# A change to a kernel

A Trainium2 kernel in Tile. Each change is traced through the code before it is run; then its result is given, and at the end why.

## The inputs

From the reference program:

~~~python
D_MODEL = 1024
BATCH = 1
SEQ = 1024
DEPTH = 1
CHUNK = 64
D_MIX = D_MODEL
SSD_WIDTH = D_MIX // 2
ATTN_WIDTH = D_MIX - SSD_WIDTH
SSD_HEAD_DIM = 64
SSD_HEADS = SSD_WIDTH // SSD_HEAD_DIM
SSD_GROUPS = 2
SSD_HPG = SSD_HEADS // SSD_GROUPS
SSD_STATE = 128
SSD_CONV = 4
SSD_CHUNK = CHUNK
XBC_DIM = SSD_WIDTH + 2 * SSD_GROUPS * SSD_STATE
ATTN_HEAD_DIM = 64
ATTN_HEADS = ATTN_WIDTH // ATTN_HEAD_DIM
LEFT_CHUNKS = 8
BAND = (LEFT_CHUNKS + 1) * CHUNK
MAX_REL = 128
N_REL = 2 * MAX_REL + 1
FFN_DIM = 2816
FFN_CONV = 3
ADA_DIM = 6 * D_MODEL
IN_SIZES = (SSD_WIDTH, XBC_DIM, SSD_HEADS, ATTN_WIDTH, ATTN_WIDTH, ATTN_WIDTH)
IN_DIM = sum(IN_SIZES)
IN_SPLITS = [int(v) for v in np.cumsum(IN_SIZES)[:-1]]
EPS = 1e-6
kernel_name = "hymba_ssd_chunkattn_convffn_adaln"
_drawn_inputs = setup_inputs
def setup_inputs(seed: int = 0) -> dict:
    key = jax.random.key(seed)
    ks = jax.random.split(key, 24)
    f32 = jnp.float32
    nrm = lambda k, shape, sc: jax.random.normal(k, shape, f32) * sc
    u = jax.random.uniform(ks[10], (DEPTH, SSD_HEADS), f32)
    dt0 = jnp.exp(u * (jnp.log(0.1) - jnp.log(0.001)) + jnp.log(0.001))
    return {
        "x": nrm(ks[0], (BATCH, SEQ, D_MODEL), 1.0),
        "c": nrm(ks[1], (BATCH, D_MODEL), 1.0),
        "norm_mix_w": 1.0 + nrm(ks[2], (DEPTH, D_MODEL), 0.05),
        "w_ada": nrm(ks[3], (DEPTH, D_MODEL, ADA_DIM), 0.02),
        "b_ada": nrm(ks[4], (DEPTH, ADA_DIM), 0.02),
        "w_in": nrm(ks[5], (DEPTH, D_MODEL, IN_DIM), D_MODEL ** -0.5),
        "ssd_conv_w": nrm(ks[6], (DEPTH, SSD_CONV, XBC_DIM), SSD_CONV ** -0.5),
        "ssd_conv_b": nrm(ks[7], (DEPTH, XBC_DIM), 0.02),
        "dt_bias": dt0 + jnp.log(-jnp.expm1(-dt0)),
        "a_log": jnp.log(jax.random.uniform(ks[8], (DEPTH, SSD_HEADS), f32, 1.0, 16.0)),
        "d_skip": 1.0 + nrm(ks[9], (DEPTH, SSD_HEADS), 0.1),
        "ssd_norm_w": 1.0 + nrm(ks[11], (DEPTH, SSD_WIDTH), 0.05),
        "rel_bias": nrm(ks[12], (DEPTH, ATTN_HEADS, N_REL), 0.5),
        "w_out": nrm(ks[13], (DEPTH, D_MIX, D_MODEL), D_MIX ** -0.5),
        "norm_ffn_w": 1.0 + nrm(ks[14], (DEPTH, D_MODEL), 0.05),
        "w_up": nrm(ks[15], (DEPTH, D_MODEL, 2 * FFN_DIM), D_MODEL ** -0.5),
        "ffn_conv_w": nrm(ks[16], (DEPTH, FFN_CONV, 2 * FFN_DIM), FFN_CONV ** -0.5),
        "w_down": nrm(ks[17], (DEPTH, FFN_DIM, D_MODEL), FFN_DIM ** -0.5),
        "final_norm_w": 1.0 + nrm(ks[18], (D_MODEL,), 0.05),
    }
def setup_inputs(seed=0):
    import zlib
    import numpy as np
    out = dict(_drawn_inputs(seed))
    spreads = {}
    factors = {'norm_mix_w': 3.016,
     'ssd_conv_b': 7.607,
     'd_skip': 27.256,
     'ssd_norm_w': 4.061,
     'rel_bias': 3.727,
     'norm_ffn_w': 2.862}
    for name, (base, spread) in spreads.items():
        noise = np.random.default_rng([zlib.crc32(name.encode()), seed]).standard_normal(out[name].shape)
        drawn = base * np.exp(spread * noise) if base else spread * noise
        out[name] = __import__('jax').numpy.asarray(drawn.astype(out[name].dtype))
    for name, factor in factors.items():
        out[name] = (out[name] * factor).astype(out[name].dtype)
    return out
~~~

## The kernel

This version passes the check below. Parts that the changes do not touch are left out, as marked.

~~~python
from contextlib import ExitStack
import numpy as np
import concourse.bass as bass
import concourse.tile as tile
from concourse import mybir
from concourse.masks import make_identity
from concourse._compat import with_exitstack
F32 = mybir.dt.float32
F32R = mybir.dt.float32r
AF = mybir.ActivationFunctionType
ALU = mybir.AluOpType
PSUM = bass.MemoryType.PSUM
P = 128
D = 1024
S = 1024
KT = D // P
NT = S // P
# ... lines 18 to 29 left out
B_ADA, NMIX, NFFN, SNW, SCW, SCB, FCW, DTB, ALOG, DSK = (
    0, 48, 56, 64, 68, 100, 108, 240, 248, 256)
NPK = 264
SH_M, SC_M, G_M, SH_F, SC_F, G_F = (8 * i for i in range(6))
def f32(ap):
    return ap.bitcast(F32)
class InOrder:
    def __init__(self, tc, eng):
        self.tc, self.eng, self.on, self.last = tc, eng, False, None
    def __getattr__(self, name):
        op = getattr(self.eng, name)
        if not self.on:
            return op
        def issue(*a, **k):
            with self.tc.issue_after(self.last) if self.last else ExitStack():
                i = op(*a, **k)
            self.last = i.ins
# ... lines 47 to 49 left out
def tile_block(ctx: ExitStack, tc: tile.TileContext, x, crep, pk, w_ada, w_first, w_ft, w_z,
               w_out, w_up, w_down, bias, fnw, out, dbg=None):
    nc = tc.nc
    V, A, T = (InOrder(tc, e) for e in (nc.vector, nc.scalar, nc.tensor))
# ... lines 54 to 57 left out
    def mm3(ps, lh, ll, rh, rl, start, stop, more=False):
        T.matmul(ps, lh, rh, start=start, stop=False, skip_group_check=more)
        T.matmul(ps, lh, rl, start=False, stop=False, skip_group_check=more)
        T.matmul(ps, ll, rh, start=False, stop=stop, skip_group_check=more)
    def split(hi, lo, src, ehi, elo, scale=None):
        if scale is not None:
            A.activation(hi, src, AF.Copy, scale=scale)
            V.scalar_tensor_tensor(lo, src, scale, f32(hi), op0=ALU.mult, op1=ALU.subtract)
            return
        i = A.activation(hi, src, AF.Copy) if ehi is A else ehi.tensor_copy(hi, src)
        return i, elo.tensor_tensor(lo, src, f32(hi), ALU.subtract)
    const = ctx.enter_context(tc.tile_pool(name="const", bufs=1))
    rw = ctx.enter_context(tc.tile_pool(name="rw", bufs=1, reuse_waits="tile"))
    es_l = ExitStack()
    wu = es_l.enter_context(tc.tile_pool(name="wu", bufs=2, reuse_waits="tile"))
    dram = ctx.enter_context(tc.tile_pool(name="dram", bufs=1, space=bass.MemoryType.DRAM))
    pkt = const.tile([P, 272], F32, name="pkt")[:, 0:NPK]
# ... lines 75 to 77 left out
    ident = const.tile([P, P], F32, name="ident")
# ... lines 79 to 95 left out
    nc.sync.dma_start(pkt, pk)
    make_identity(nc, ident)
# ... lines 98 to 102 left out
    def mod_col(ft, t, at=None):
        nc.sync.dma_start(t, w_ada[ft])
        with tc.issue_after(at) if at else ExitStack():
            V.tensor_tensor_reduce(out=t, in0=t, in1=rowa, scale=1.0, scalar=0.0,
                                   op0=ALU.mult, op1=ALU.add, accum_out=modc[:, ft:ft + 1])
    def row_of(cols, dst, psp, tag, bufs, ones, tmp):
        for hh in range(2):
            t = tmp()
            ps = psp.tile([P, 512], F32, tag=tag, bufs=bufs, name="rowps")
            V.tensor_tensor(t.rearrange("p (a b) -> p a b", a=4),
                            ident.unsqueeze(1).to_broadcast([P, 4, P]),
                            cols[:, 4 * hh:4 * hh + 4].unsqueeze(2).to_broadcast([P, 4, P]), ALU.mult)
            T.matmul(ps, ones, t, start=True, stop=True)
            A.activation(dst[hh], ps, AF.Copy)
    wls = []
    def wu_pair(src, hieng, loeng):
# ... lines 119 to 121 left out
        if not wls:
            wls.append(wu.tile([P, 2, 1024], F32R, tag="w2", bufs=1, name="wl"))
        wl = wls[0][:, rawc[0] % 2, :]
        split(wh, wl, t, hieng, loeng)
# ... lines 126 to 148 left out
    V.tensor_scalar(rowb, rowa, 0.5, None, op0=ALU.mult)
    A.activation(rowa, rowb, AF.Tanh)
    V.scalar_tensor_tensor(rowa, rowa, 1.0, rowb, op0=ALU.add, op1=ALU.mult)
# ... lines 152 to 155 left out
    def mod_scale(dst, sc, nw, kt, n=1):
        t = stat(n)
        V.tensor_tensor(t, modc[:, sc + kt:sc + kt + n], pkt[:, B_ADA + sc + kt:B_ADA + sc + kt + n],
                        ALU.add)
        V.scalar_tensor_tensor(dst[:, kt:kt + n], t, 1.0, pkt[:, nw + kt:nw + kt + n],
                               op0=ALU.add, op1=ALU.mult)
    def mod_shift(dst, sh, kt, n=1):
        V.tensor_tensor(dst[:, kt:kt + n], modc[:, sh + kt:sh + kt + n],
                        pkt[:, B_ADA + sh + kt:B_ADA + sh + kt + n], ALU.add)
    V.tensor_scalar(pkt[:, SCW:FCW], pkt[:, SCW:FCW], 0.5, None, op0=ALU.mult)
    V.tensor_scalar(pkt[:, SNW:SCW], pkt[:, SNW:SCW], 512.0 ** 0.5, None, op0=ALU.mult)
    qk = {}
    vv = vp.tile([P, NT, 2, 2, 2, 64], F32R, name="v")
# ... lines 169 to 171 left out
    def evac_qkv(p, which, hh, ps, tmp, tps):
        d = qk[p]
        c = slice(hh * 512, hh * 512 + 512)
        rows = ((slice(0, 64), slice(64, 128)), (slice(64, 128), slice(0, 64)))
        if which == 0:
            for q, (r, o) in zip(d["q"], rows):
                split(q[r, c], q[o, c], ps[r, :], A, V, scale=0.125)
        elif which == 1:
            for kh, kl, (r, o) in zip(d["kh"], d["kl"], rows):
                split(kh[r, c], kl[r, c], ps[r, :], A, V)
                for k in (kh, kl):
                    nc.sync.dma_start(f32(k[o, c]), f32(k[r, c]))
        else:
            A.activation(tmp, ps, AF.Copy)
            for j in range(4):
                T.transpose(tps[:, j * P:(j + 1) * P], tmp[:, j * P:(j + 1) * P], ident)
            b = slice(4 * hh, 4 * hh + 4)
            tv = tps.rearrange("p (a h b) -> p a h b", a=4, h=2)
            split(d["v"][:, b, :, 0, :], d["v"][:, b, :, 1, :], tv, A, V)
    def norm_to(xt, dst, ms):
        A.activation(dst, xt, AF.Square, scale=1.0 / 32.0, accum_out=ms)
    def h_block(tps, a, b, kt, hi, lo, tmp):
        A.activation(tmp, tps, AF.Identity, scale=a[:, kt:kt + 1], bias=b[:, kt:kt + 1])
# ... lines 195 to 203 left out
    for st in range(NT):
        xts.append(qk_tile(F32))
    for p in (0, 1):
        new_pair(p)
    for st in range(4):
# ... lines 209 to 214 left out
        V.tensor_scalar(xts[st], xts[st], r, None, op0=ALU.mult)
    for st in range(4):
        norm1(st)
    adw = wu.tile([P, 2, 1024], F32, tag="w2", bufs=1, name="adat2")
    def first_qk(acc, n, hh, kts):
        w = slice(n * P, (n + 1) * P)
        for kt in kts:
            mm3(c4(acc), wsh[:, kt, w], ws_lo(kt)[:, w], *ht(hh, kt), kt == 0, kt == KT - 1)
    def first_v(vps, hh, kts):
        for b, ps in enumerate(vps):
            for kt in kts:
                h = T.on
                T.on, T.last = True, T.last if h else None
# ... lines 228 to 230 left out
                T.on = h
    def evac_v(vps, hh):
        for b, ps in enumerate(vps):
            st = 4 * hh + 2 * b
            o = vv[:, st:st + 2].rearrange("p j q h s d -> p (j q h) s d")
            split(o[:, :, 0, :], o[:, :, 1, :], ps.rearrange("p j (a d) -> p (j a) d", d=64), A, V)
    for hh in range(2):
# ... lines 238 to 244 left out
        for kt in range(KT):
            if hh == 0:
# ... lines 247 to 252 left out
                split(wsh[:, kt, :], ws_lo(kt), t, A, V)
                for st in range(4, NT):
# ... lines 255 to 259 left out
            for j in range(4):
                T.transpose(tps[:, j * P:(j + 1) * P], xts[4 * hh + j][:, kt * P:(kt + 1) * P], ident)
# ... lines 262 to 268 left out
        T.on, T.last = True, None
        if hh == 0:
# ... lines 271 to 277 left out
            A.activation(k1, accs[3], AF.Copy)
# ... lines 279 to 283 left out
        T.on = False
# ... lines 285 to 289 left out
    ya = yp.tile([P, NT, 512], F32, tag="y", name="ya")
# ... lines 291 to 296 left out
    def tp_tile():
        return ps1.tile([P, 512], F32, tag="tp", bufs=2, name="tp")
    def attn_scores(p, i, bt):
# ... lines 300 to 304 left out
        st = [s_tile(), s_tile()]
        for h in range(2):
            for pi, (a, w) in enumerate(parts):
                for ti, kn in enumerate(("kh", "kl")):
                    T.matmul(st[h][:, 512 * pi:512 * pi + w], d["q"][h][:, i * P:(i + 1) * P],
                             d[kn][h][:, j0 * P + a:j0 * P + a + w], start=ti == 0, stop=ti == 1)
        res = []
        for h in range(2):
# ... lines 313 to 320 left out
            V.tensor_tensor_reduce(out=dst, in0=src, in1=bsl, scale=-1.0, scalar=3e38,
                                   op0=ALU.add, op1=ALU.min, accum_out=nm)
            pv_ = pt_[:, 0:n]
            A.activation(pv_, pv_, AF.Exp, scale=-1.0, bias=nm, accum_out=rs)
            rr = stat()
            last_v[:] = [V.reciprocal(rr, rs).ins]
            G.tensor_scalar(pv_, pv_, rr, None, op0=ALU.mult)
            res.append(pt_)
        return res
    def attn_pv(p, u, h, p0, p1):
# ... lines 331 to 334 left out
        for j in range(lo1, i0 + 1):
            blocks.append((j, 0, 256))
        blocks.append((i1, 128, 128))
        if lo0 < lo1:
            blocks.append((lo0, 0, 128))
# ... lines 340 to 342 left out
        while done < nb:
            bank, used = [], 0
            while done + len(bank) < nb and used + blocks[done + len(bank)][2] <= 512:
                b = blocks[done + len(bank)]
                bank.append((b, used))
                used += b[2]
            tps = tp_tile()
            for (j, c0, n), o in bank:
                if c0 == 0:
                    T.transpose(tps[:, o:o + P], p0[:, (j - lo0) * P:(j - lo0 + 1) * P], ident)
                if c0 + n == 256:
                    o1 = o + P - c0
                    T.transpose(tps[:, o1:o1 + P], p1[:, (j - lo1) * P:(j - lo1 + 1) * P], ident)
# ... lines 356 to 358 left out
            split(hi, lo, tps[:, 0:used], A, V)
            for bi, ((j, c0, n), o) in enumerate(bank):
                g = done + bi
                w = d["v"][:, j, h, :, :].rearrange("p a b -> p (a b)")
                T.matmul(pv[:, c0:c0 + n], w, hi[:, o:o + n], start=g == 0, stop=False)
                T.matmul(pv[:, c0:c0 + n], w, lo[:, o:o + n], start=False, stop=g == nb - 1)
            done += len(bank)
        r = slice(64 * h, 64 * h + 64)
        tl = ptp.tile([64, 256], F32, tag="tl", bufs=2, name="tl")
        A.activation(tl, pv[64:128, :], AF.Copy)
# ... lines 369 to 371 left out
    last_v, early = [], {}
    mtq, todo = [], [m + kt for m in (G_M, SC_F, SH_F, G_F) for kt in range(KT)]
    def attention(p, extra=()):
        extra = dict(extra)
        bt = []
        for h in range(2):
# ... lines 378 to 381 left out
            bt.append(t)
        for u in range(4):
# ... lines 384 to 387 left out
            if p == 3:
                if u < 2:
                    early[4 + 2 * u] = wu_pair(w_ft[4 + 2 * u], A, G)
# ... lines 391 to 394 left out
    def gemm_ft(wh, wl, outs):
        for hh in range(2):
            for kt in range(KT):
                w = slice(kt * P, (kt + 1) * P)
                mm3(c4(outs[hh]), wh[:, w], wl[:, w], *ht(hh, kt), kt == 0, kt == KT - 1)
    def gemm_part(p, which):
# ... lines 401 to 405 left out
        for hh in range(2):
            tmp = tps = None
            if which == 2:
                tmp, tps = p_tile()[:, 0:512], tp_tile()
            evac_qkv(p, which, hh, outs[hh], tmp, tps)
    def conv_silu(ft, dst, th2):
        wh, wl = early.pop(ft) if ft in early else wu_pair(w_ft[ft], A, G)
        ps = s_tile()
        gemm_ft(wh, wl, [ps[:, 0:512], ps[:, 512:1024]])
        w = [pkt[:, SCW + 4 * ft + j:SCW + 4 * ft + j + 1] for j in range(4)]
        A.activation(dst, ps, AF.Identity, scale=w[3], bias=pkt[:, SCB + ft:SCB + ft + 1])
# ... lines 417 to 419 left out
        for hh in range(2):
            c = slice(hh * 512, hh * 512 + 512)
            th = th2()
            A.activation(th, dst[:, c], AF.Tanh)
            last = V.scalar_tensor_tensor(dst[:, c], th, 1.0, dst[:, c], op0=ALU.add, op1=ALU.mult)
        return last.ins
# ... lines 426 to 430 left out
            gemm_part(p + 1, w)
    mtq += [qk_tile(F32) for _ in range(6)][2:]
    attention(3)
    es_at.close()
    xsp = es_y.enter_context(tc.tile_pool(name="xsp", bufs=1, side="right", reuse_waits="tile"))
    xs = xsp.tile([P, NT, 512], F32, name="xs")
    x1 = (ya, xs)
    es_b = ExitStack()
    bcx = es_b.enter_context(tc.tile_pool(name="bcx", bufs=1, side="right", reuse_waits="tile"))
    bt_ = [bcx.tile([P, S], F32, name=f"bt{g}") for g in range(2)]
    ct_ = [bcx.tile([P, S], F32, name=f"ct{g}") for g in range(2)]
    thp = es_b.enter_context(tc.tile_pool(name="thp", bufs=1, side="right", reuse_waits="tile"))
    def th512():
        return thp.tile([P, 512], F32, tag="th", bufs=2, name="th")
    bcp = es_b.enter_context(tc.tile_pool(name="bcp", bufs=1, side="right", reuse_waits="tile"))
    zs = bcp.tile([P, NT, 520], F32, name="zs")
    sm = {n: bcp.tile([P, 64], F32, name="sm_" + n)
          for n in ("e", "t", "t2", "p", "dt")}
    sm["nx"], sm["adt"] = sm["p"], sm["e"]
    adh = bcp.tile([P, 64], F32R, name="adh")
    adl = bcp.tile([P, 64], F32R, name="adl")
    ex3 = bcp.tile([P, 192], F32, name="ex3")
    for i, n in enumerate(("ea", "de", "cd")):
        sm[n] = ex3[:, 64 * i:64 * i + 64]
    tle1 = bcp.tile([P, 2, P], F32, name="tle1")
    tle, ones = tle1[:, 0, :], tle1[:, 1, :]
    sgtr = bcp.tile([P, P], F32R, name="sgtr")
    na = bcp.tile([P, 16], F32, name="na")[:, 0:8]
    wos = bcp.tile([P, 3, D], F32, name="wos")
    es_t = ExitStack()
    es_g = ExitStack()
    gm1 = es_g.enter_context(tc.tile_pool(name="gmp", bufs=1, side="left")).tile([P, 512], F32, name="gm1")
    wosc, stc_, pin = [0], [0], []
    def stage():
        i, stc_[0] = (0, 1, 2, 3, 4, 0, 1, 4)[stc_[0]], stc_[0] + 1
        return wos[:, i, :] if i < 3 else raws[:, i - 3, :]
    def conv_mods(n, at):
        for _ in range(CMODS[n]):
            wosc[0] += 1
            mod_col(todo.pop(0), wos[:, wosc[0] % 3, :], at)
    for g in range(2):
        conv_mods(2 * g, conv_silu(4 + g, bt_[g], th512))
        conv_mods(2 * g + 1, conv_silu(6 + g, ct_[g], th512))
    sgt_ = th512()[:, 0:P]
    G.memset(ones, 1.0)
    G.affine_select(out=tle, in_=ones, compare_op=ALU.is_ge, fill=0.0, base=0,
                    pattern=[[1, P]], channel_multiplier=-1)
    G.affine_select(out=sgt_, in_=ones, compare_op=ALU.is_gt, fill=0.0, base=0,
                    pattern=[[-1, P]], channel_multiplier=1)
    V.tensor_copy(sgtr, sgt_)
    sgt = f32(sgtr)
    for ft in range(4):
        xt = bcp.tile([P, S], F32, tag="rm", bufs=2, name="xst")
        conv_mods(4 + ft, conv_silu(ft, xt, th512))
        for hh in range(2):
            tps = tp_tile()
            for j in range(4):
                T.transpose(tps[:, j * P:(j + 1) * P], xt[:, (4 * hh + j) * P:(4 * hh + j + 1) * P],
                            ident)
            A.activation(xs[:, 4 * hh:4 * hh + 4, ft * P:(ft + 1) * P],
                         tps.rearrange("p (a b) -> p a b", a=4), AF.Copy)
    halves = [slice(0, 512), slice(512, 1024)]
    order = [4, 5, 6, 7, 0, 1, 2, 3]
    ws = [[], []]
    def wout_load(dh, j):
        t = stage()
        for b in range(2):
            nc.sync.dma_start(t[:, b * 512:(b + 1) * 512], w_out[order[2 * j + b], :, halves[dh]])
        return t
    def wout_fold(t):
        tv = t.rearrange("p (a b) -> p a b", a=2)
        V.tensor_tensor(tv, tv, rowb[:, 0:512].unsqueeze(1).to_broadcast([P, 2, 512]), ALU.mult)
# ... lines 503 to 516 stand in the diff
    wzp = es_t.enter_context(tc.tile_pool(name="wzp", bufs=1, side="right", reuse_waits="tile"))
    def wz_weights(ch):
        ws = []
        for a in range(4):
            th_ = wzp.tile([P, 2, 288], F32R, tag="wzh", bufs=WZB, name="wzh")[:, :, 0:260]
            tl_ = wzp.tile([P, 2, 288], F32R, tag="wzl", bufs=WZB, name="wzl")[:, :, 0:260]
            t = raw_tile(520)
            nc.sync.dma_start(t, w_z[ch, :, a * 520:(a + 1) * 520])
# ... lines 525 to 531 stand in the diff
            ps = s_tile()[:, 0:260]
        for kt in range(KT):
# ... lines 534 to 539 stand in the diff
        V.scalar_tensor_tensor(zs[:, st, ch * 260:ch * 260 + nz], th[:, 0:nz], 1.0, ps[:, 0:nz],
                               op0=ALU.add, op1=ALU.mult)
# ... lines 542 to 547 stand in the diff
        V.scalar_tensor_tensor(c8(sm["nx"]), dtr, -1.0, dtr, op0=ALU.mult, op1=ALU.min)
        A.activation(sm["e"], sm["nx"], AF.Exp)
        A.activation(na, pkt[:, ALOG:ALOG + 8], AF.Exp)
        V.tensor_scalar(sm["t"], sm["e"], 2.0, None, op0=ALU.add)
        V.reciprocal(sm["t"], sm["t"])
        V.tensor_tensor(sm["t"], sm["t"], sm["e"], ALU.mult)
        V.tensor_tensor(sm["t2"], sm["t"], sm["t"], ALU.mult)
        V.tensor_scalar(sm["p"], sm["t2"], 1.0 / 15.0, None, op0=ALU.mult)
        for k in range(6, 0, -1):
            V.scalar_tensor_tensor(sm["p"], sm["p"], 1.0 / (2 * k + 1), sm["t2"], op0=ALU.add,
                                   op1=ALU.mult)
        V.scalar_tensor_tensor(sm["p"], sm["p"], 1.0, sm["t"], op0=ALU.add, op1=ALU.mult)
        V.tensor_scalar(c8(sm["t"]), dtr, 0.0, None, op0=ALU.max)
        V.scalar_tensor_tensor(sm["dt"], sm["p"], 2.0, sm["t"], op0=ALU.mult, op1=ALU.add)
# ... lines 562 to 568 stand in the diff
        A.activation(ex3, dps[:, 0:192], AF.Exp)
    def hb(n, c):
        return sm[n][:, c * 8:c * 8 + 8].unsqueeze(2).to_broadcast([P, 8, 64])
    def h8(ap):
        return ap.rearrange("p (h d) -> p h d", h=8)
    chain = []
    def pe(op, *a, **k):
        with tc.issue_after(chain[0]) if chain and chain[0] else ExitStack():
# ... lines 577 to 622 stand in the diff
    gbias = [pkt[:, B_ADA + o:B_ADA + o + 8] for o in (G_M, G_F)]
    V.tensor_tensor(gcol[:, 0:8], modc[:, G_M:G_M + 8], gbias[0], ALU.add)
    WORDER = [(0, 0), (0, 1), (1, 0), (1, 1), (0, 2), (0, 3), (1, 2), (1, 3)]
    wt = {}
    def wout_get(*slots):
        for j in slots:
            wt[j] = wout_load(*WORDER[j])
    for st in range(NT):
        z_tile(1, st, wz)
        if st == 0:
            row_of(gcol[:, 0:8], (rowb[:, 0:512], gm1), ps1, "tp", 2, ones, rm512)
            wout_get(0, 1, 4)
        if st == 2:
            V.tensor_tensor(gcol[:, 8:16], modc[:, G_F:G_F + 8], gbias[1], ALU.add)
            row_of(gcol[:, 8:16], [rowa[:, h] for h in halves], ps1, "tp", 2, ones, rm512)
        if st in (3, 4, 5):
            j = (0, 1, 4)[st - 3]
# ... lines 640 to 658 stand in the diff
    ps2b = es_p2b.enter_context(tc.tile_pool(name="ps2b", bufs=1, space=PSUM, side="left",
                                             reuse_waits="tile"))
    es_p2a = ExitStack()
    ps2a = es_p2a.enter_context(tc.tile_pool(name="ps2a", bufs=1, space=PSUM, side="right",
                                             reuse_waits="tile"))
    sp = es_b.enter_context(tc.tile_pool(name="sp", bufs=1, side="right", reuse_waits="tile"))
    state = [sp.tile([P, 512], F32, name=f"state{i}") for i in range(2)]
    def x_tile():
        return ps2b.tile([P, 512], F32, tag="x", bufs=PB[1], name="xps")
    def sg_tile():
        return ps2a.tile([P, 512], F32, tag="seg", bufs=PB[2], name="sg")
    def ssd_tile(name):
        return ps2a.tile([P, 512], F32, tag="ssd", bufs=PB[3], name=name)
    def ssd_y(c, xdt, xdd, cb, ms_):
        cs = slice(c * P, (c + 1) * P)
        prev, cur = state[c % 2], state[(c + 1) % 2]
        ydp = ssd_tile("ydp")
        for h in range(8):
            pe(T.matmul, ydp[:, h * 64:h * 64 + 64], ms_[h // 4][:, h % 4, :],
               xdt[:, h * 64:h * 64 + 64], start=True, stop=True)
        y = sp.tile([P, 512], F32, tag="yy", bufs=2, name="yy")
        G.tensor_tensor(h8(y), h8(xs[:, c, :]),
                        pkt[:, DSK:DSK + 8].unsqueeze(2).to_broadcast([P, 8, 64]), ALU.mult)
        t = sp.tile([P, 512], F32, tag="yt", bufs=2, name="yt")
        if c > 0:
            yop = ssd_tile("yop")
            for g in range(2):
                pe(T.matmul, yop[:, g * 256:g * 256 + 256], ct_[g][:, cs], prev[:, g * 256:g * 256 + 256],
                   start=True, stop=True)
        if c < NT - 1:
            stp = ssd_tile("stp")
            for g in range(2):
                pe(T.matmul, stp[:, g * 256:g * 256 + 256], cb[:, 2 + g, :],
                   xdd[:, g * 256:g * 256 + 256], start=True, stop=True)
            if c > 0:
                G.tensor_tensor(h8(cur), h8(prev), hb("cd", c), ALU.mult)
                V.tensor_tensor(cur, stp, cur, ALU.add)
            else:
                A.activation(cur, stp, AF.Copy)
        V.tensor_tensor(y, ydp, y, ALU.add)
        if c > 0:
            V.tensor_tensor(h8(t), h8(yop), hb("ea", c), ALU.mult)
            V.tensor_tensor(y, y, t, ALU.add)
        V.tensor_tensor(y, y, zs[:, c, 0:512], ALU.mult)
        ms = stat()
        A.activation(t, y, AF.Square, accum_out=ms)
        r = rstd(ms, 512.0 * EPS)
        A.activation(y, y, AF.Copy, scale=r)
        return y
    def ssd_turn(c, y):
        tps = x_tile()
        for j in range(4):
            pe(T.transpose, tps[:, j * P:(j + 1) * P], y[:, j * P:(j + 1) * P], ident)
        A.activation(xs[:, c, :], tps, AF.Copy)
    x1d = dram.tile([S, D], F32, name="x1d")
    gfd = dram.tile([P, D], F32, name="gfd")
    nc.sync.dma_start(gfd, rowa)
    NM = (KH + 1) // 2
    def kn(m):
        return min(2, KH - 2 * m)
    gd = {}
    for m in range(NM):
        for n, names in (("x", ("b11",)), ("y", ("t1", "t3")), ("z", ("t2", "t4", "b21", "b22"))):
            t = gd[n, m] = dram.tile([kn(m), P, len(names), 512], F32, name=f"g{n}{m}")
            for j, g in enumerate(names):
                gd[g, m] = t[:, :, j, :]
    mod_scale(affn, SC_F, NFFN, 0, KT)
    mod_shift(bffn, SH_F, 0, KT)
    xr_, yq, wps, xrs = {}, {}, {}, []
    def wout_rhs(st, part):
        if st < NT:
            y = yq[st, part] = wu.tile([P, 2, 4, P], F32R, tag="wh", name="yhl")
            split(y[:, 0], y[:, 1], x1[part][:, st, :].rearrange("p (a b) -> p a b", a=4), A, V)
    def wout_half(n, ks=slice(0, 8), fill=()):
        st, part = n // 2, n % 2
        if ks.start == 0:
            if part == 0:
                if not xrs:
                    xrs.append(wu.tile([P, 2, 2, 512], F32, tag="w2", bufs=1, name="xr"))
                xr_[st] = xrs[0][:, st % 2]
                nc.sync.dma_start(xr_[st].rearrange("p a b -> p (a b)"), x[st * P:(st + 1) * P, :])
                wps[st] = [ps2b.tile([P, 512], F32, tag="wo", bufs=PB[0], name="wops")
                           for _ in range(2)]
            for q in ((0,), (1, 2))[n] if n < 2 else (n + 1,):
                wout_rhs(q // 2, q % 2)
        y = yq[st, part]
        for dh, k in [(dh, k) for dh in range(2) for k in range(4)][ks]:
            w = ws[dh][4 * part + k]
            ps = wps[st][dh]
            f, l = part == 0 and k == 0, part == 1 and k == 3
            pe(T.matmul, ps, y[:, 0, k, :], w[0], start=f, stop=False)
            pe(T.matmul, ps, y[:, 0, k, :], w[1], start=False, stop=False)
            pe(T.matmul, ps, y[:, 1, k, :], w[0], start=False, stop=l)
        if part == 1 and ks.stop == 8:
            wout_row(st, *fill)
    def wout_row(st, mid=(), end=()):
        xr = xr_.pop(st)
        m = [stat(), stat()]
        for dh in range(2):
            src = wps[st][dh]
            if dh:
                src = x1[dh][:, st, :]
                V.tensor_tensor(src, wps[st][dh], gm1, ALU.mult)
            V.tensor_tensor(xr[:, dh, :], src, xr[:, dh, :], ALU.add)
            nc.scalar.dma_start(x1d[st * P:(st + 1) * P, halves[dh]], xr[:, dh, :])
            A.activation(x1[dh][:, st, :], xr[:, dh, :], AF.Square, scale=1.0 / 32.0, accum_out=m[dh])
        for fn in mid:
            fn()
        scale_[:] = [(st, xr, rstd2(m))]
        for fn in end:
            fn()
        if not chain:
            row_scale()
    scale_ = []
    def row_scale(at=None):
        for st, xr, r in scale_:
            for dh in range(2):
                with tc.issue_after(at) if at else ExitStack():
                    if st == NT - 1 and dh == 1:
                        V.tensor_scalar(x1[dh][:, st, :], xr[:, dh, :], r, None, op0=ALU.mult)
                    else:
                        A.activation(x1[dh][:, st, :], xr[:, dh, :], AF.Copy, scale=r)
        scale_[:] = []
    def rstd2(m):
        ms, r = stat(), stat()
        V.scalar_tensor_tensor(ms, m[0], EPS, m[1], op0=ALU.add, op1=ALU.add)
# ... lines 785 to 798 stand in the diff
            wout_half(c)
    ssd_turn(*turn)
    chain[:] = []
    row_scale()
    es_b.close()
    es_p2a.close()
    es_h = ExitStack()
    hc1 = es_h.enter_context(tc.tile_pool(name="hc1", bufs=1, side="right", reuse_waits="tile"))
    hp = es_h.enter_context(tc.tile_pool(name="hp", bufs=1, side="right", reuse_waits="tile"))
    hca = es_h.enter_context(tc.tile_pool(name="hca", bufs=1, side="right", reuse_waits="tile"))
    hq = es_h.enter_context(tc.tile_pool(name="hq", bufs=1, side="right", reuse_waits="tile"))
    es_f = ExitStack()
    ps3 = es_f.enter_context(tc.tile_pool(name="ps3", bufs=1, space=PSUM, side="right",
                                          reuse_waits="tile"))
    hb_, hr = {}, {}
    def h_new(pool, n):
        hb_[n] = [pool.tile([P, 4, 512], F32R, tag=n + p, name=n + p) for p in "hl"]
    def h_raw(sts):
        g, half = len(sts), sts[0] // 4
        for k0 in range(0, KT, 4 // g):
            tps = x_tile()
            for a in range(4 // g):
                kt = k0 + a
                for i, st in enumerate(sts):
                    o = (a * g + i) * P
                    T.transpose(tps[:, o:o + P], x1[kt // 4][:, st, kt % 4 * P:(kt % 4 + 1) * P], ident)
            for a in range(4 // g):
                kt = k0 + a
                n = (("b11", "b12"), ("b21", "b22"))[kt // 4][half]
                o = hr[n][:, kt % 4, sts[0] % 4 * P:(sts[0] % 4 + g) * P]
                i_, sc, bs = tps[:, a * g * P:(a + 1) * g * P], affn[:, kt:kt + 1], bffn[:, kt:kt + 1]
                if kt >= 4 and sts == (NT - 1,):
                    V.tensor_scalar(o, i_, sc, bs, op0=ALU.mult, op1=ALU.add)
                else:
                    A.activation(o, i_, AF.Identity, scale=sc, bias=bs)
    def h_split(n, src, j=slice(0, 4), c=slice(0, 512)):
        split(hb_[n][0][:, j, c], hb_[n][1][:, j, c], hr[src][:, j, c], A, V)
    def a_tile():
        return hp.tile([P, 2, S], F32, tag="a", bufs=2, name="a")
    rc = [0]
    HOMES = ((rw, "w0"), (rw, "w1"), (wu, "w2"), (hq, "r12"), (hq, "r22"))
    FIRST, AGAIN = (0, 1, 2, 0, 1, 3, 4), (2, 0, 1, 3, 4)
    def ring():
        n, rc[0] = rc[0], rc[0] + 1
        i = FIRST[n] if n < 7 else AGAIN[(n - 7) % 5]
        pool, tag = HOMES[i]
        return pool.tile([P, 2, 2, 512], F32R, tag=tag, bufs=1, name="w")
    cgc, cgt = [0], []
    def c_tile(n):
        if n == "v":
            return wu.tile([P, S], F32, tag="wh", name="cv")
        if not cgt:
            cgt.append(hca.tile([P, 2, S], F32, tag="cg", name="cg"))
        cgc[0] += 1
        return cgt[0][:, cgc[0] % 2, :]
    def wsplit(src, n=2):
        w = ring()[:, :, 0:n, :]
        last_split[:] = split(w[:, 0], w[:, 1], src, A, V)
        return w
    last_split = []
    PRODS = dict(P1=(0, "b11", "X"), P2=(1, "b21", "X"), Q4=(2, "t4", "Y"), Q5=(4, "t1", "Z"),
                 Q6=(5, "t2", "Y"), Q7=(6, "t3", "Y"), P3=(7, "b22", "Z"))
    class Unit:
        def __init__(self, i):
            self.i, self.b, self.ps, self.w, self.done = i, (ya, xs)[i // KH], {}, {}, set()
            nc.sync.dma_start(self.b[:, 0, :], w_up[i, :, 0, :])
            nc.sync.dma_start(self.b[:, 1:4, :], w_up[i, :, 1:4, :])
        def sums(self, rows=(4, 5, 6, 7)):
            b = self.b
            for o, i0, i1 in ((4, 2, 3), (5, 4, 0), (6, 0, 3), (7, 5, 1)):
                if o not in rows:
                    continue
                V.tensor_tensor(b[:, o, :], b[:, i0, :], b[:, i1, :], ALU.add)
# ... lines 872 to 875 left out
        def product(self, p):
# ... lines 877 to 881 left out
            for kt in range(4):
                c = slice(kt * P, (kt + 1) * P)
# ... lines 884 to 886 left out
        def post(self, p, ps):
            if p == "P1":
                self.v = c_tile("v")
                A.activation(self.v[:, 0:512], ps, AF.Copy)
# ... lines 891 to 894 left out
            elif p == "P2":
                if "Q6" not in self.done:
                    self.g = c_tile("g")
                A.activation(self.g[:, 0:512], ps, AF.Copy)
# ... lines 899 to 909 left out
        def conv(self, s, c):
            a = self.a[:, s, :]
            w = [pkt[:, FCW + 6 * self.i + 3 * s + j:FCW + 6 * self.i + 3 * s + j + 1] for j in range(3)]
            A.activation(a, c, AF.Copy, scale=w[2])
# ... lines 914 to 947 left out
    for sts in ((0, 1), (2, 3)):
        h_raw(sts)
        c = slice(sts[0] * P, sts[-1] * P + P)
        for n in ("b11", "b21"):
            h_split(n, n, c=c)
        for n in (0, 1):
            wout_half(8 + sts[0] + n)
# ... lines 955 to 958 left out
    sums(slice(0, 256))
    for n in (12, 13):
        wout_half(n)
    T.on = True
    wout_half(14)
# ... lines 964 to 967 left out
    V.on = A.on = True
    h_raw((6,))
    sums(slice(256, 384))
    u0, u1 = units
    row = lambda u, o: (lambda: u.sums((o,)))
    wout_half(15, fill=([row(u0, 4), row(u1, 4)], [row(u0, 5)]))
# ... lines 974 to 978 left out
    c = slice(384, 512)
# ... lines 980 to 991 left out
    def h_last(n, src):
        for j in range(2):
            h_split(n, src, slice(2 * j, 2 * j + 2))
# ... lines 995 to 1013 left out
    def prep_s4(units):
        w = ring()
        for j, u in enumerate(units):
            split(w[:, 0, j, :], w[:, 1, j, :], u.b[:, 7, :], A, V)
# ... lines 1018 to 1020 left out
    V.on = A.on = T.on = False
# ... lines 1022 to 1028 left out
    bufs = {}
# ... lines 1030 to 1043 left out
    def load(key, m):
# ... lines 1045 to 1059 left out
        with tc.issue_after(last_load[0]) if last_load else ExitStack():
            i = nc.sync.dma_start(t, src.rearrange("k p c -> p k c"))
        last_load[:] = [i.ins]
# ... lines 1063 to 1077 left out
    def down_first():
        loads(("a11", "b11"), range(NM - 1))
        loads(("a11",), (NM - 1,))
        pre = []
        for m in range(2):
            a, b = res["a11", m], take("b11", m)
            pre.append((wsplit(a), wsplit(b)))
            los.append(last_split[1].ins)
        return pre
    for q in range(KH):
# ... lines 1088 to 1091 left out
        order = ("Q7", "Q4", "P3") if q == 0 else ("P1", "Q6", "Q5", "Q7", "P2", "Q4", "P3")
        for n, p in enumerate(order):
            for u in units:
                if p not in u.w and p != "P3":
                    u.prep(p, order[n + 1])
            if p == "P3" and q:
                prep_s4(units)
            if p == "P3" and q == KH - 1:
                pre = down_first()
            with tc.issue_after(los[0]) if los else ExitStack():
# ... lines 1102 to 1121 left out
    def add(o, a, b):
        with tc.issue_after(los[max(0, len(los) - 3)]):
# ... lines 1124 to 1140 left out
    def split_pair(p, m):
        ab = [wsplit(t, kn(m)) for t in operands(p, m)]
        los.append(last_split[1].ins)
        pump()
        return ab
    def step(ps, ab, k, sts):
        a, b = (t[:, :, k % 2, :] for t in ab)
        for st in sts:
            c = slice(st * P, (st + 1) * P)
            mm3(ps[st], b[:, 0, c], b[:, 1, c], a[:, 0, :], a[:, 1, :], k == 0, k == KH - 1)
    def product(p, ps, ready=(), tail=False, between=None):
        last = []
        for m in RM:
            ab = ready[m] if m < len(ready) else split_pair(p, m)
            if between:
                between(m)
            for k in range(2 * m, 2 * m + kn(m)):
                if tail and m >= NM - 2:
                    last.append((ab, k))
                else:
                    step(ps, ab, k, R4)
        return last
# ... lines 1163 to 1165 left out
    def gate(t, st, dh):
        V.tensor_tensor(t, t, gf[:, halves[dh]], ALU.mult)
        x = xt_()
        with tc.issue_after(last_load[0]):
            nc.sync.dma_start(x, x1d[st * P:(st + 1) * P, halves[dh]])
        V.tensor_tensor(t, t, x, ALU.add)
    def final(st, lo, hi):
        t = fins[st % 3]
        m = [stat(), stat()]
        for dh, src in enumerate((lo, hi)):
            A.activation(t[:, halves[dh]], src, AF.Square, scale=1.0 / 32.0, accum_out=m[dh])
# ... lines 1177 to 1183 left out
    with tc.issue_after(last_split[0].ins), tc.issue_after(last_split[1].ins):
# ... lines 1185 to 1190 left out
    def late(m):
        if m == 3:
            with tc.issue_after(last_split[0].ins), tc.issue_after(last_split[1].ins):
# ... lines 1194 to 1201 left out
    product("P1", X, pre, between=late)
    p1, u2 = (rows([c_tile(n), c_tile(n)]) for n in "gv")
    for st in R4:
        A.activation(p1[st], X[st], AF.Copy)
    X = banks("e")
    product("Q5", X)
    for st in R4:
        A.activation(q5[st], X[st], AF.Copy)
    X = banks("d")
    product("Q6", X)
    for st in R4:
        V.tensor_tensor(u2[st], p1[st], X[st], sub)
    for st in R4:
# ... lines 1215 to 1218 left out
    for st in R4:
        V.tensor_tensor(u3[st], X[st], u2[st], sub)
    for st in R4:
        V.tensor_tensor(u2[st], u2[st], q5[st], ALU.add)
        V.tensor_tensor(q5[st], u3[st], q5[st], sub)
    for st in R4:
# ... lines 1225 to 1228 left out
    for st in R4:
        V.tensor_tensor(u3[st], u3[st], X[st], ALU.add)
    for st in R4:
# ... lines 1232 to 1234 left out
    W = banks("d")
    last = product("P2", W, tail=True)
    for st in R4:
        V.tensor_tensor(u2[st], u2[st], Z[st], ALU.add)
    for st in R4:
        gate(u2[st], 4 + st, 0)
        final(4 + st, u2[st], q5[st])
    for st in R4:
        for ab, k in last:
# ... lines 1244 to 1253 left out
def _layout(i):
    a = {k: np.asarray(v) for k, v in i.items()}
    w_in = a["w_in"][0]
    cols = lambda v, n: v.reshape(n, P).T
# ... lines 1258 to 1270 left out
    wz = np.concatenate([w_in[:, 0:512], w_in[:, 1536:1544]], axis=1)
    w_z = wz.reshape(KT, P, 2, 260).transpose(2, 1, 0, 3).reshape(2, P, KT * 260)
# ... lines 1273 to 1276 left out
    arrs = dict(
        x=a["x"][0], crep=np.broadcast_to(a["c"], (P, D)), pk=pk,
        w_ada=a["w_ada"][0].T.reshape(48, P, D), w_first=w_first, w_ft=w_ft, w_z=w_z,
# ... lines 1280 to 1282 left out
def kernel(**inputs):
# ... lines 1284 to 1288 left out
    for name, v in _layout(inputs).items():
        arrays[f"in_{name}_dram"] = v
        args.append(nc.dram_tensor(f"in_{name}_dram", v.shape, mybir.dt.from_np(v.dtype),
# ... lines 1292 to 1297 left out
~~~

## The check

Each version is built for the chip and then run in the instruction-level simulator with its race detector on. The run must end, and the outputs must be finite and agree with the reference within bounds. A version can fail by a data race, a semaphore race, a deadlock, NaN or inf, wrong values, a read of memory that it has not written, or a refusal by the build. The simulator fills memory that was never written with NaN and refuses most reads of bytes that still belong to an earlier tile. Tile gives a tile its slot at its first write; tiles of one tag take their slots in the order in which the code first writes them, while other ready work may be reordered; a deadlock over slots is found when the kernel is built.

## Change 1, to the kernel above

~~~diff
--- before.py
+++ after.py
@@ -503,14 +503,13 @@
     def wout_split(slot, t):
         dh, j = WORDER[slot]
         h, l = (n[slot // 4][:, slot % 4].rearrange("p a b -> p (a b)") for n in (hth, htl))
-        with tc.issue_after(pin[0]), tc.issue_after(pin[1]):
-            if j < 2:
-                split(h, l, t, A, V)
-            else:
-                for b in range(2):
-                    c = slice(512 * b, 512 * b + 512)
-                    k = SNW + order[2 * j + b]
-                    split(h[:, c], l[:, c], t[:, c], A, V, scale=pkt[:, k:k + 1])
+        if j < 2:
+            split(h, l, t, A, V)
+        else:
+            for b in range(2):
+                c = slice(512 * b, 512 * b + 512)
+                k = SNW + order[2 * j + b]
+                split(h[:, c], l[:, c], t[:, c], A, V, scale=pkt[:, k:k + 1])
         ws[dh] += [(h[:, k:k + 512], l[:, k:k + 512]) for k in (0, 512)]
     def rm512():
         return bcp.tile([P, S], F32, tag="rm", bufs=2, name="gt")[:, 0:512]
@@ -525,7 +524,7 @@
             split(th_, tl_, t.rearrange("p (a b) -> p a b", a=2), A, V, scale=0.5)
             ws.append((th_, tl_))
         return ws
-    def z_tile(ch, st, wz):
+    def z_mm(ch, st, wz):
         if st % 4 > 1:
             ps = psv.tile([P, 512], F32, tag=("acc", "pv")[st % 4 - 2], bufs=1, name="zps")[:, 0:260]
         else:
@@ -534,6 +533,8 @@
             mm3(ps, hth[st // 4][:, st % 4, kt, :], htl[st // 4][:, st % 4, kt, :],
                 wz[kt // 2][0][:, kt % 2, :],
                 wz[kt // 2][1][:, kt % 2, :], kt == 0, kt == KT - 1)
+        return ps
+    def z_evac(ch, st, ps):
         nz = 260
         th = wzp.tile([P, 272], F32, tag="zt", bufs=1, name="zt")
         A.activation(th[:, 0:nz], ps[:, 0:nz], AF.Tanh)
@@ -542,6 +543,8 @@
         if ch == 1:
             V.scalar_tensor_tensor(zs[:, st, 512:520], ps[:, 252:260], 2.0,
                                    pkt[:, DTB:DTB + 8], op0=ALU.mult, op1=ALU.add)
+    def z_tile(ch, st, wz):
+        z_evac(ch, st, z_mm(ch, st, wz))
     def dt_prep():
         dtr = zs[:, :, 512:520]
         c8 = lambda t: t.rearrange("p (c h) -> p c h", c=8)
@@ -562,7 +565,8 @@
         V.scalar_tensor_tensor(sm["adt"].rearrange("p (c h) -> p c h", c=8),
                                sm["dt"].rearrange("p (c h) -> p c h", c=8), -1.0,
                                na.unsqueeze(1).to_broadcast([P, 8, 8]), op0=ALU.mult, op1=ALU.mult)
-        pin[:] = [i.ins for i in split(adh, adl, sm["adt"], A, V)]
+        split(adh, adl, sm["adt"], A, V)
+    def dt_sums():
         dps = tp_tile()
         for i, m in enumerate((tle, sgt, ones)):
             T.matmul(dps[:, 64 * i:64 * i + 64], m, sm["adt"], start=True, stop=True)
@@ -577,46 +581,57 @@
             i = op(*a, **k)
         if chain:
             chain[0] = i.ins
-    def ssd_pre(c, xp_, sgp_, between=None):
-        cs = slice(c * P, (c + 1) * P)
+    def pre_x(c):
         xdt = bcp.tile([P, 512], F32, tag="xdt", bufs=2, name="xdt")
         xdd = bcp.tile([P, 512], F32, tag="xdd", bufs=2, name="xdd")
         V.tensor_tensor(h8(xdt), h8(xs[:, c, :]), hb("dt", c), ALU.mult)
         G.tensor_tensor(h8(xdd), h8(xdt), hb("de", c), ALU.mult)
+        return xdt, xdd
+    def pre_rm(c, g):
+        rm = bcp.tile([P, 2, 4, P], F32R, tag="rm", bufs=2, name="rm")
+        hs = slice(c * 8 + 4 * g, c * 8 + 4 * g + 4)
+        for h in range(4):
+            A.activation(rm[:, 0, h, :], tle, AF.Copy, scale=f32(adh)[:, hs.start + h:hs.start + h + 1])
+        if g == 0:
+            V.tensor_tensor(rm[:, 1], tle.unsqueeze(1).to_broadcast([P, 4, P]),
+                            f32(adl)[:, hs].unsqueeze(2).to_broadcast([P, 4, P]), ALU.mult)
+        else:
+            for h in range(4):
+                A.activation(rm[:, 1, h, :], tle, AF.Copy,
+                             scale=f32(adl)[:, hs.start + h:hs.start + h + 1])
+        return rm
+    def pre_sg(rm, sg):
+        for i in range(2):
+            pe(T.matmul, sg, sgtr, rm[:, i].rearrange("p h l -> p (h l)"), start=i == 0, stop=i == 1)
+        return sg
+    def pre_cb(c, cbp):
+        cs = slice(c * P, (c + 1) * P)
+        for i in range(2):
+            pe(T.matmul, cbp[:, i * P:(i + 1) * P], bt_[i][:, cs], ct_[i][:, cs],
+               start=True, stop=True)
+        for i in range(2):
+            pe(T.transpose, cbp[:, (2 + i) * P:(3 + i) * P], bt_[i][:, cs], ident)
+        cb = bcp.tile([P, 4, P], F32, tag="cb", bufs=1, name="cb")
+        V.tensor_tensor(cb.rearrange("p (a b) l -> p a b l", a=2),
+                        cbp.rearrange("p (a b l) -> p a b l", a=2, b=2),
+                        tle1.unsqueeze(2).to_broadcast([P, 2, 2, P]), ALU.mult)
+        return cb
+    def pre_m(g, sg, cb):
+        m = th512().rearrange("p (h l) -> p h l", h=4)
+        pin1 = A.activation(m, sg.rearrange("p (h l) -> p h l", h=4), AF.Exp)
+        pin2 = V.tensor_tensor(m, m, cb[:, g:g + 1, :].to_broadcast([P, 4, P]), ALU.mult)
+        pin[:] = [pin1.ins, pin2.ins]
+        return m
+    def ssd_pre(c, xp_, sgp_, between=None, early=None):
+        xdt, xdd = early["x"] if early else pre_x(c)
         ms_ = []
         for g in range(2):
-            rm = bcp.tile([P, 2, 4, P], F32R, tag="rm", bufs=2, name="rm")
-            hs = slice(c * 8 + 4 * g, c * 8 + 4 * g + 4)
-            for h in range(4):
-                A.activation(rm[:, 0, h, :], tle, AF.Copy, scale=f32(adh)[:, hs.start + h:hs.start + h + 1])
+            sg = pre_sg(early[g] if early else pre_rm(c, g), sgp_())
             if g == 0:
-                V.tensor_tensor(rm[:, 1], tle.unsqueeze(1).to_broadcast([P, 4, P]),
-                                f32(adl)[:, hs].unsqueeze(2).to_broadcast([P, 4, P]), ALU.mult)
-            else:
-                for h in range(4):
-                    A.activation(rm[:, 1, h, :], tle, AF.Copy,
-                                 scale=f32(adl)[:, hs.start + h:hs.start + h + 1])
-            sg = sgp_()
-            for i in range(2):
-                pe(T.matmul, sg, sgtr, rm[:, i].rearrange("p h l -> p (h l)"), start=i == 0, stop=i == 1)
-            if g == 0:
-                cbp = xp_()
-                for i in range(2):
-                    pe(T.matmul, cbp[:, i * P:(i + 1) * P], bt_[i][:, cs], ct_[i][:, cs],
-                       start=True, stop=True)
-                for i in range(2):
-                    pe(T.transpose, cbp[:, (2 + i) * P:(3 + i) * P], bt_[i][:, cs], ident)
-                cb = bcp.tile([P, 4, P], F32, tag="cb", bufs=1, name="cb")
-                V.tensor_tensor(cb.rearrange("p (a b) l -> p a b l", a=2),
-                                cbp.rearrange("p (a b l) -> p a b l", a=2, b=2),
-                                tle1.unsqueeze(2).to_broadcast([P, 2, 2, P]), ALU.mult)
+                cb = pre_cb(c, xp_())
                 if between:
                     between()
-            m = th512().rearrange("p (h l) -> p h l", h=4)
-            pin1 = A.activation(m, sg.rearrange("p (h l) -> p h l", h=4), AF.Exp)
-            pin2 = V.tensor_tensor(m, m, cb[:, g:g + 1, :].to_broadcast([P, 4, P]), ALU.mult)
-            ms_.append(m)
-        pin[:] = [pin1.ins, pin2.ins]
+            ms_.append(pre_m(g, sg, cb))
         return xdt, xdd, cb, ms_
     wz = wz_weights(1)
     gcol = const.tile([P, 16], F32, name="gcol")
@@ -640,19 +655,45 @@
             wout_fold(wt[j])
     wz = wz_weights(0)
     wout_get(5, 2)
-    for st in range(NT):
-        z_tile(0, st, wz)
-        if st == 0:
-            wout_fold(wt[5])
-            dt_prep()
-        if st == 3:
-            for j in (0, 1, 2):
-                wout_split(j, wt[j])
-            wout_get(3, 6, 7)
-            pre0 = ssd_pre(0, tp_tile, tp_tile)
-            wout_split(3, wt[3])
-        if st >= 4:
-            wout_split(st, wt[st])
+    V.on = A.on = T.on = True
+    V.last = A.last = T.last = None
+    zp = z_mm(0, 0, wz)
+    dt_prep()
+    z_evac(0, 0, zp)
+    wout_fold(wt[5])
+    zp = z_mm(0, 1, wz)
+    r0 = pre_rm(0, 0)
+    dt_sums()
+    x0 = pre_x(0)
+    z_evac(0, 1, zp)
+    wout_split(0, wt[0])
+    zp = z_mm(0, 2, wz)
+    r1 = pre_rm(0, 1)
+    g0 = pre_sg(r0, tp_tile())
+    z_evac(0, 2, zp)
+    zp = z_mm(0, 3, wz)
+    cb = pre_cb(0, tp_tile())
+    m0 = pre_m(0, g0, cb)
+    wout_split(1, wt[1])
+    z_evac(0, 3, zp)
+    zp = z_mm(0, 4, wz)
+    g1 = pre_sg(r1, tp_tile())
+    wout_split(2, wt[2])
+    wout_get(3, 6, 7)
+    m1 = pre_m(1, g1, cb)
+    pre0 = *x0, cb, [m0, m1]
+    z_evac(0, 4, zp)
+    zp = z_mm(0, 5, wz)
+    pre1 = {g: pre_rm(1, g) for g in range(2)}
+    pre1["x"] = pre_x(1)
+    z_evac(0, 5, zp)
+    zp = z_mm(0, 6, wz)
+    wout_split(3, wt[3])
+    wout_split(4, wt[4])
+    z_evac(0, 6, zp)
+    zp = z_mm(0, 7, wz)
+    wout_split(5, wt[5])
+    z_evac(0, 7, zp)
     es_t.close()
     es_p1.close()
     es_p2b = ExitStack()
@@ -785,14 +826,20 @@
         G.tensor_tensor(r, ms, mhalf[:, 0:1], ALU.pow)
         return r
     pre, turn = pre0, None
-    chain[:] = [None]
+    T.on = False
+    chain[:] = [T.last]
     for c in range(NT):
         y = ssd_y(c, *pre)
+        if c == 0:
+            wout_split(6, wt[6])
+            wout_split(7, wt[7])
+            V.on = A.on = False
         if turn:
             ssd_turn(*turn)
         turn = (c, y)
         if c < NT - 1:
-            pre = ssd_pre(c + 1, x_tile, sg_tile, lambda: wout_half(c, slice(0, 3)))
+            pre = ssd_pre(c + 1, x_tile, sg_tile, lambda: wout_half(c, slice(0, 3)),
+                          pre1 if c == 0 else None)
             row_scale(pin[0])
             wout_half(c, slice(3, 8))
         else:
~~~

### Trace

1. Hunks in order.
   - `wout_split` loses the two `issue_after(pin[..])` scopes. It touches `hth`, `htl`, `wt[slot]` and `ws`.
   - `z_tile` becomes `z_mm` (PSUM tags `acc`, `pv` or an `s_tile`) and `z_evac` (tag `zt`, buffer `zs`).
   - `dt_prep` stops after the split into `adh`/`adl` and no longer sets `pin`. `dt_sums` takes the `tp` bank and writes `ex3`.
   - `ssd_pre` is cut into `pre_x`, `pre_rm`, `pre_sg`, `pre_cb` and `pre_m` (tags `xdt`, `xdd`, `rm`, `tp`, `cb`, `th`).
   - The `z_tile(0, ...)` loop is written out by hand, with V, A and T in program order.
   - The chunk loop starts `chain` from `T.last`, does splits 6 and 7 after `ssd_y(0)`, and hands `pre1` to the first `ssd_pre`.

2. Does a split overwrite normalised activations still needed? `wout_split(slot)` writes `hth[slot // 4][:, slot % 4]` and `htl` likewise. `z_mm(0, st)` reads exactly index `st`, so split s must follow `z_mm(0, s)` in code. Split 0 follows z_mm 1; split 1 follows z_mm 3; split 2 follows z_mm 4; splits 3 and 4 follow z_mm 6; split 5 follows z_mm 7; splits 6 and 7 come in the chunk loop. Every write has its reader ahead of it in code, so each is a tracked write-after-read.

3. Is `ws` built in the right order? `WORDER` gives dh=0 slots 0, 1, 4, 5 and dh=1 slots 2, 3, 6, 7, and the calls still run 0 to 7. The first reader is `wout_half(0, slice(0, 3))`, called by `between` in `ssd_pre(1)`. That comes after `wout_split(7, wt[7])` at c == 0, so both lists hold 8 entries.

4. Staging buffers. `stage()` yields 0, 1, 2, 3, 4, 0, 1, 4 for loads 0, 1, 4, 5, 2, 3, 6, 7. Load 3 reuses `wos[0]` (slot 0's), load 6 reuses `wos[1]` (slot 1's), and load 7 reuses `raws[1]` (slot 2's). `wout_get(3, 6, 7)` stands after `wout_split(2, wt[2])`, and splits 0 and 1 are earlier still. Slot 4 stays in `wos[2]`, and slot 5 stays in `raws[0]` until its split. Slot 5 is folded before it is split. Slots 0, 1 and 4 were folded in the ch=1 loop, and dh=1 slots need no fold because `gm1` multiplies later.

5. Splits 6 and 7 now run after `es_t.close()` and `es_p1.close()`. Do they read a closed pool? `wos` is in `bcp`, owned by `es_b`, which closes after the chunk loop. `wzp` is the printed pool of `es_t`, and neither split names it. The allocation of `raws` is left out, and nothing printed puts it in a closed stack. Between the load and split 7, no printed line calls `raw_tile` or `stage`.

6. `pin` was first filled in `dt_prep`. Who reads it now before a write? `wout_split` no longer reads it. `row_scale(pin[0])` comes after `ssd_pre(c + 1)`, and by then `pre_m` has filled it for both g. The removed scopes added only same-engine issue edges, so no data wait goes with them.

7. `tp`, two slots: dps, g0, cbp, g1 in code order. cbp needs dps's slot, freed by `A.activation(ex3, ...)`, which is earlier on A than anything that waits for cbp. g1 needs g0's or cbp's slot, freed by the Exp of `pre_m(0, g0, cb)` or by the product that writes `cb`. On T, z_mm 4 and then `pre_sg(r1, ...)` follow that. No instruction ahead in a chain waits for one behind it.

8. `rm`, two slots: r0, r1, then the two tiles of `pre1`. They need the reads of r0 and r1, which are the `pre_sg` matmuls after z_mm 2 and after z_mm 4. The A and V writes of `pre1` stand after z_mm 5 in code, and z_mm 6 and z_mm 7 do not wait for them. The next `rm` tile is `ssd_pre(2)`'s, after `ssd_pre(1)` has consumed `early[0]` and `early[1]`.

9. The remaining slots.
   - `xdt`/`xdd` have two each: chunks 0 and 1 are live together. Chunk 2 asks after `ssd_y(1)`, with chunk 0's reads in `ssd_y(0)`.
   - `cb` has one: chunk 1's is written in `ssd_pre(1)`, after the `stp` matmuls and both `pre_m` reads of chunk 0.
   - `th` has two: m0 and m1 are read by `ssd_y(0)`, then replaced.
   - `zt` has one: each `z_evac` ends its reads before the next starts.
   - z PSUM: each `z_evac(0, st)` precedes `z_mm(0, st + 1)` in code, so a z tile's reads stand before any reuse of its slot.

10. Could the forced order on three engines close a cycle across them? Around `dt_sums`: T does z_mm 1, then dps, waiting for `sm["adt"]` from V. V wrote it before `z_evac(0, 0)`. A does the `r0` activations, then the Exp on dps. V's `xdt` needs only `sm["dt"]`, while `xdd` on G waits for `ex3`, and G is not chained. Around the middle: A's Exp of g0 waits for T's `pre_sg`, and V's product waits for `cb`, written by V just before. At the end: A's tanh of z7 waits for z_mm 7, the last of T's chain. Each wait points backward in code. Starting with `last = None` leaves earlier work free, and that work depends on nothing later.

11. Values before first read. `pre_rm(0, 0)` runs before `dt_sums` and reads `adh`, `adl` and `tle`, the first two written by the split ending `dt_prep`. `pre_x(0)` reads `sm["de"]`, a view of `ex3`, after `dt_sums`. `dt_prep` reads `zs[:, :, 512:520]`, written by `z_evac(1, st)` for all eight st. `z_evac(0, 0)` writes columns 0 to 259, disjoint from these. `sm["adt"]` shares `sm["e"]`, and nothing rewrites it before the dps matmuls.

12. Early chunk 1 against in-place writes to `xs`: `pre_x(1)` reads `xs[:, 1, :]`. The only overwrite is `ssd_turn(1, y)`, reached in trip c=2. `ssd_turn(0)` touches `xs[:, 0, :]` only.

13. PSUM accumulation. `pre_sg` starts at i == 0 and stops at i == 1 in its own bank. The Trainium skill's PSUM page says a start clears the written-bits of a whole bank over the quadrants written. `cbp` holds only closed single-matmul groups and transposes, and dps three single matmuls. Each z tile runs its 24 matmuls with nothing else in its bank. Clearing bits therefore costs no partial sum.

14. Builder-side shapes and names. `pre0 = *x0, cb, [m0, m1]` gives the four arguments of `ssd_y`. `early` is keyed 0, 1 and "x". `pin1.ins` under `A.on` needs `issue` to return the instruction; that return is in left-out lines 47 to 49, and `wout_half(14)` already takes `i.ins` through `pe` with `T.on` set. `chain[:] = [T.last]` holds z_mm 7's last matmul, a TensorE instruction, so the edges of `pe` stay on one engine. Later `T.on = True` keeps an old `last`, giving an edge only to a finished point.

15. In-order V and A stay on through `mod_scale`, `mod_shift` and `ssd_y(0)`. The new PSUM pools there wait for `ps1` readers, all earlier in code. `rstd` uses work on G whose inputs are earlier. Splits 6 and 7 follow on A and V and wait for DMAs whose slots were freed by splits 1 and 2. No cycle appears. Operands and engines match the old code, and no buffer grows.

16. Weighing: no fault was found. The riskiest new access is splits 6 and 7 writing `hth[1]` and reading `wt[6]`, `wt[7]` after the pools close. It is closed by `wout_split(7, wt[7])` standing before the first `ssd_pre(c + 1, ...)`, with `bcp`, which holds `wt[6]`, still open until `es_b.close()`; `wt[7]` lies in `raws`, which nothing printed puts in a closed stack. The next risk is a slot cycle under the forced order, closed by each release preceding its reuse in code. The forecast is that the version will pass.

Verdict before the run: it passes the check (chance of passing: 86 in 100).

### Result

The version passed the check.

## Why change 1 passed

A near version read memory that it had not written, or went out of bounds:

~~~text
RuntimeError: Attempt to read data for sbuf tensor ex3_2870 (id: 227) accessed memory that's potentially conflicting with
  - p_2604 (line 296, id: 202)
~~~

From that version to this one:

~~~diff
--- before.py
+++ after.py
@@ -663,7 +663,7 @@
     wout_fold(wt[5])
     zp = z_mm(0, 1, wz)
-    x0 = pre_x(0)
     r0 = pre_rm(0, 0)
     dt_sums()
+    x0 = pre_x(0)
     z_evac(0, 1, zp)
     wout_split(0, wt[0])
~~~

The easiest break was splitting `dt_prep`. `ex3`, whose middle third is `sm["de"]`, is now written only in `dt_sums`, by `A.activation(ex3, dps[:, 0:192], AF.Exp)`. `pre_x` reads it in `G.tensor_tensor(h8(xdd), h8(xdt), hb("de", c), ALU.mult)`. In code order `dt_sums()` stands before `x0 = pre_x(0)`, so the Exp is the recorded writer and the G read depends on it. The kernel before the change was protected because `dt_prep()` at `st == 0` contained the Exp, ahead of `ssd_pre(0, ...)` at `st == 3`.

The near version called `pre_x(0)` first. The message names a read of `ex3_2870` in bytes possibly still belonging to `p_2604`: at that point `ex3` had no earlier write, so the bytes held an earlier tile's data. The message does not print the reading instruction; likely it is the G multiply, the only `ex3` read moved ahead. `pre_rm(0, 0)` reads only `adh`, `adl` and `tle`, so it may precede `dt_sums()`.

The deciding rule: Tile orders a read after writes already traced, and cannot supply one that comes later in code. Conduct on a chip was not run.

The trace in hindsight. The forecast was right. Step 11 decided it: it saw `sm["de"]` as a view of `ex3` and closed the read with `dt_sums`, though step 16 ranked other accesses riskier. Two steps are false. Step 14 says that `wout_half(14)` "already takes `i.ins` through `pe` with `T.on` set", but `chain` is emptied before it, so `if chain:` skips `i.ins` there; that `issue` returns the instruction rested on the left-out lines alone. Step 12: "The only overwrite is `ssd_turn(1, y)`". `x1 = (ya, xs)`, so `wout_row(1)` also writes `xs[:, 1, :]`, first in trip c=3, and `row_scale` does later; all follow `pre_x(1)`, so the closing stands. Step 5 rested on the unseen allocation of `raws`, and step 14 on left-out lines 47 to 49. The pass settles the first for the simulator, and the second and the slot-cycle doubt of steps 7 to 10 for the build.

To carry over. When a preparation function is cut in two and its consumers are interleaved by hand, list every view of each buffer the second half writes and check that each first read through any alias comes after that half in code.
